# A change to a kernel

A Trainium2 kernel in raw Bass. Each change is traced through the code before it is run; then its result is given, and at the end why.

## The inputs

From the reference program:

~~~python
D_MODEL = 1024
BATCH = 1
SEQ = 512
DEPTH = 1
DEC_BATCH = 1
DEC_SEQ = 32
PAST_LEN = 1024
CHUNK = 64
Q_BLOCK = 128
EPS = 1e-6
GLA_HEADS = 4
GLA_DK = D_MODEL // 2 // GLA_HEADS
GLA_DV = D_MODEL // GLA_HEADS
GLA_RANK = 16
GLA_TAU = 16.0
GLA_CHUNK = 64
DIFF_HEADS = 8
DIFF_DH = D_MODEL // DIFF_HEADS // 2
DIFF_DV = 2 * DIFF_DH
N_GROUPS = 4
EXPERTS_PER_GROUP = 4
N_EXPERTS = N_GROUPS * EXPERTS_PER_GROUP
TOP_K = 2
D_EXPERT = 512
EXPERT_BLOCK = 128
GLA_QK = GLA_HEADS * GLA_DK
GLA_V = GLA_HEADS * GLA_DV
DIFF_QK = DIFF_HEADS * 2 * DIFF_DH
DIFF_V = DIFF_HEADS * DIFF_DV
IN_SIZES = (GLA_QK, GLA_QK, GLA_V, GLA_V, GLA_RANK, DIFF_QK, DIFF_QK, DIFF_V, D_MODEL, D_MODEL)
D_IN = sum(IN_SIZES)
kernel_name = "gla_diffattn_hmoe_streaming_step"
~~~

The reference program's inputs, by name, type and shape:

~~~text
x_prompt: float32 [1, 512, 1024]
x_sample: float32 [1, 32, 1024]
cache_k: float32 [1, 1, 1024, 8, 128]
cache_v: float32 [1, 1, 1024, 8, 128]
state_gla: float32 [1, 1, 4, 128, 256]
norm_mix: float32 [1, 1024]
w_in: float32 [1, 1024, 8208]
w_decay: float32 [1, 16, 512]
b_decay: float32 [1, 512]
gla_norm: float32 [1, 256]
w_proj_a: float32 [1, 1024, 1024]
lambda_q1: float32 [1, 64]
lambda_k1: float32 [1, 64]
lambda_q2: float32 [1, 64]
lambda_k2: float32 [1, 64]
diff_norm: float32 [1, 128]
w_proj_b: float32 [1, 1024, 1024]
w_out: float32 [1, 1024, 1024]
norm_ffn: float32 [1, 1024]
w_router_group: float32 [1, 1024, 4]
b_router_group: float32 [1, 4]
w_router_expert: float32 [1, 1024, 16]
b_router_expert: float32 [1, 16]
w_gate: float32 [1, 16, 1024, 512]
w_up: float32 [1, 16, 1024, 512]
w_down: float32 [1, 16, 512, 1024]
norm_final: float32 [1024]
~~~

## The kernel

This version passes the check below. Parts that the changes do not touch are left out, as marked.

~~~python
from contextlib import ExitStack
import concourse.bass as bass
from concourse import mybir
ALU = mybir.AluOpType
ACT = mybir.ActivationFunctionType
F32 = mybir.dt.float32
F16 = mybir.dt.float16
I32 = mybir.dt.int32
AX_X = mybir.AxisListType.X
P = 128
D = 1024
KC = D // P
TP = 512
TS = 32
NT = TP + TS
TILES = [(i * P, P) for i in range(TP // P)] + [(TP, TS)]
NTILE = len(TILES)
HALF = NT // 2
PAST = 1024
VBUF = 3
EPS = 1e-6
CHUNK = 64
GH, DK, DV = 4, 128, 256
RANK = 16
TAU = 16.0
NCH = TP // CHUNK + 1
DH, DVB = 8, 128
DQ = 64
LAM_INIT = 0.2
NG, EG = 4, 4
NE = NG * EG
FE = 512
CAP = 128
MORE = (NT - 1) // CAP
NOVF = 2 * NT // CAP
NBLK = NE + NOVF
BIG = 1e30
WC = 256
RING = 2
SPLIT = ("qa", "ka", "va", "ra", "ga", "qb", "kb", "vb", "gb")
F32R = mybir.dt.float32r
C_QA, C_KA, C_VA, C_RA, C_CODE = 0, 512, 1024, 2048, 3072
C_QB, C_KB, C_VB, C_GA, C_GB = 3088, 4112, 5136, 6160, 7184
# ... lines 44 to 69 left out
def build(nc, x_prompt, x_sample, cache_k, cache_v, state_gla, norm_mix, w_in, w_decay, b_decay, gla_norm, w_proj_a,
# ... lines 71 to 83 left out
    h2_rows = nc.dram_tensor("h2_rows", (NT, D), F32)
    y_rows = nc.dram_tensor("y_rows", (NBLK * CAP, D), F32)
    h2_rows, y_rows = h2_rows.ap(), y_rows.ap()
    ctx = ExitStack()
    with ctx:
        def sem(name):
            return ctx.enter_context(nc.semaphore(name))
        def sb(name, shape, dt=F32, stack=ctx):
            return stack.enter_context(nc.sbuf_tensor(name, shape, dt))
        ps = ctx.enter_context(nc.psum_tensor("ps", [P, 8, 512], F32))
# ... lines 94 to 120 left out
        S = sb("S", [P, 2, GH, DV], stack=low)
# ... lines 122 to 170 left out
        merge.close()
        dense.close()
        ex = ExitStack()
        wg = sb("wg", [P, 2, KC, FE], stack=ex)
        wu = sb("wu", [P, 2, KC, FE], stack=ex)
        wd = sb("wd", [P, 2, FE // P, D], stack=ex)
        xg = sb("xg", [P, 2, D], stack=ex)
        xgT = sb("xgT", [P, 2, KC, P], stack=ex)
        sg = sb("sg", [P, FE], stack=ex)
        hh = sb("hh", [P, 2, FE], stack=ex)
        hhT = sb("hhT", [P, FE // P, P], stack=ex)
        yo = sb("yo", [P, 2, D], stack=ex)
        x2 = sb("x2", [P, NTILE, D], stack=ex)
        gffn = sb("gffn", [P, D], stack=ex)
# ... lines 185 to 206 left out
        def rep(ap, axis, n):
            a = ap.unsqueeze(axis)
            shape = list(a.shape)
            shape[axis] = n
            return a.broadcast_to(shape)
        def after(eng, s, value):
            if not (isinstance(value, int) and value <= 0):
                eng.wait_ge(s, value)
# ... lines 215 to 217 left out
        def u_of(kind, nth, a, b):
            return next(u for u, d in enumerate(units) if (d["kind"], d["nth"], d["a"], d["b"]) == (kind, nth, a, b))
# ... lines 220 to 265 left out
        s_h2x, s_h2T, s_lgm, s_lg = sem("s_h2x"), sem("s_h2T"), sem("s_lgm"), sem("s_lg")
        s_gd, s_ge, s_ed, s_ee = sem("s_gd"), sem("s_ge"), sem("s_ed"), sem("s_ee")
        s_A, s_rank, s_oh, s_ohu, s_tok, s_slot = (sem(n) for n in ("s_A", "s_rank", "s_oh", "s_ohu", "s_tok", "s_slot"))
        s_wg, s_wu, s_wd = ([sem(f"s_{n}{i}") for i in range(2)] for n in ("wg", "wu", "wd"))
        s_xg = [sem("s_xg0"), sem("s_xg1")]
        s_xt, s_xtA, s_xtD, s_gu, s_sg, s_hh, s_at, s_hhT, s_dn, s_yA, s_yD = (
            sem(n) for n in ("s_xt", "s_xtA", "s_xtD", "s_gu", "s_sg", "s_hh", "s_at", "s_hhT", "s_dn", "s_yA", "s_yD"))
        s_yst = [sem("s_yst0"), sem("s_yst1")]
        s_zero = sem("s_zero")
        s_exdone = sem("s_exdone")
# ... lines 276 to 278 left out
        def hook(u, *what):
            hooks.setdefault(u, []).append(what)
# ... lines 281 to 294 left out
        def tile_ring(n):
            return ring[:, n % RING]
        def rows_of(dst, d, bank):
            a, cols = d["a"], slice(WC * d["nth"], WC * d["nth"] + WC)
            if a < NTILE - 1:
                return dst[:, a:a + 2, cols], ps[:, bank].rearrange("p (i n) -> p i n", n=WC)
            p0 = P - TS if d["tile"] in split_at else 0
            return dst[0:TS, a, cols], ps[p0:p0 + TS, bank, 0:WC]
        def emptied(eng, u):
            eng.wait_ge(s_ev[units[u]["eng"]], units[u]["count"])
        block = ctx.enter_context(nc.Block())
        @block.sync
        def _(sp):
            dram = {"w_in": w_in, "w_proj_a": w_proj_a, "w_proj_b": w_proj_b, "w_out": w_out}
            for n, (name, col) in enumerate(wtiles):
                if n - RING in split_at:
                    sp.wait_ge(s_lo, split_at[n - RING] + 1)
                elif n >= RING:
                    sp.wait_ge(s_unit, stage_units[n - RING][-1] + 1)
                src = dram[name][0, :, col:col + WC].rearrange("(c p) n -> p c n", p=P)
                sp.dma_start(ring[:, n % RING, :].rearrange("p (c n) -> p c n", c=KC), src).then_inc(s_w[n % RING], 16)
            sp.wait_ge(s_unit, last_unit + 1)
            def load_expert(e, slot):
                e1 = bass.ds(e, 1)
                sp.dma_start(wg[:, slot], w_gate[0, e1].rearrange("a (c p) n -> p (a c) n", p=P)).then_inc(s_wg[slot], 16)
                sp.dma_start(wu[:, slot], w_up[0, e1].rearrange("a (c p) n -> p (a c) n", p=P)).then_inc(s_wu[slot], 16)
                return w_down[0, e1].rearrange("a (c p) n -> p (a c) n", p=P)
            for e in range(2):
                src = load_expert(e, e)
                sp.dma_start(wd[:, e], src).then_inc(s_wd[e], 16)
            with sp.Fori(0, NE // 2 - 1) as it:
                for k in range(2):
                    sp.wait_ge(s_gu, it * 2 + (k + 1))
                    src = load_expert(it * 2 + (k + 2), k)
                    sp.wait_ge(s_dn, it * 2 + (k + 1))
                    sp.dma_start(wd[:, k], src).then_inc(s_wd[k], 16)
            sp.wait_ge(s_slot, 1)
            n_ovf = sp.value_load(ovi[0:1, 0:1], min_val=0, max_val=NOVF)
            for i in range(NOVF):
                e = sp.value_load(ovi[0:1, 1 + i:2 + i], min_val=0, max_val=NE - 1)
                with sp.If(n_ovf > i):
                    sp.wait_ge(s_gu, NE + i)
                    sp.wait_ge(s_dn, NE + i)
                    src = load_expert(e, 0)
                    sp.dma_start(wd[:, 0], src).then_inc(s_wd[0], 16)
            for i, (t0, n) in enumerate(TILES):
                sp.wait_ge(s_fo, i + 1)
                dst = y_prompt[0, t0:t0 + n] if i < NTILE - 1 else y_sample[0]
                sp.dma_start(dst, fo[0:n, i % 2]).then_inc(s_out[i % 2], 16)
            sp.wait_ge(s_out[0], 48)
            sp.wait_ge(s_out[1], 32)
            for i in range(2):
                sp.wait_ge(s_kst[i], 16 * ((NTILE + 1 - i) // 2))
                sp.wait_ge(s_h2st[i], 16 * ((NTILE + 1 - i) // 2))
            sp.wait_ge(s_vst, 32)
            sp.wait_ge(s_Sst, 32)
        @block.gpsimd
        def _(pool):
            steps = [0]
            def step(ins):
                steps[0] += 1
                ins.then_inc(s_pool, 1)
                pool.wait_ge(s_pool, steps[0])
# ... lines 358 to 405 left out
            def load_cache(h):
                pool.dma_start(kraw[:, h % 2], cache_k[0, 0, :, h, :].rearrange("(c p) d -> p c d", p=P)).then_inc(s_kc[h % 2], 16)
                if h >= VBUF:
                    pool.wait_ge(s_hpv, h - VBUF + 1)
                pool.dma_start(vc[:, h % VBUF], cache_v[0, 0, :, h, :].rearrange("(c p) d -> p c d", p=P)).then_inc(s_vc[h % VBUF], 16)
# ... lines 411 to 436 left out
            def rows_in(i):
                n = TILES[i][1]
                pool.wait_ge(s_h2, i + 1)
                pool.dma_start(h2_rows[TILES[i][0]:TILES[i][0] + n], h2[0:n, i % 2]).then_inc(s_h2st[i % 2], 16)
# ... lines 441 to 445 left out
            def gather(j, slot):
                pool.indirect_dma_start(xg[:, slot], None, h2_rows,
                                        bass.IndirectOffsetOnAxis(slot_i[:, j:j + 1], 0)).then_inc(s_xg[slot], 16)
# ... lines 449 to 467 left out
        def _(act):
            steps = [0]
            def step(ins):
                steps[0] += 1
                ins.then_inc(s_act, 1)
                act.wait_ge(s_act, steps[0])
# ... lines 474 to 499 left out
            def take_apart(n):
                k = split_at[n]
                act.wait_ge(s_w[n % RING], 16 * (n // RING + 1))
                if k >= 2:
                    act.wait_ge(s_unit, stage_units[split_tiles[k - 2]][-1] + 1)
                act.activation(w_hi[:, k % 2], tile_ring(n), ACT.Copy).then_inc(s_hi, 1)
# ... lines 506 to 559 left out
            def attention():
# ... lines 561 to 590 left out
                for g in range(2):
# ... lines 592 to 606 left out
                    for b in range(3):
# ... lines 608 to 612 left out
                        act.activation(pTs_v[0:rows, 4 * b:4 * b + nb].rearrange("p c q -> p (c q)"),
                                       ps[0:rows, 6 + b % 2, 0:nb * P], ACT.Copy).then_inc(s_spT, 1)
                    head_norm(TS, 0)
            def probs_out(k):
                w = P * (k % 4 + 1)
                act.wait_ge(s_px, k + 1)
                if k >= 2:
                    act.wait_ge(s_pvq, k - 1)
                act.activation(pT[:, k % 2, 0:w], ps[:, k % 2, 0:w], ACT.Copy).then_inc(s_pT, 1)
            take_apart(0)
            take_apart(1)
            for u, d in enumerate(units):
                if d["eng"] == "A":
# ... lines 626 to 629 left out
                    if d["token_major"]:
                        dst, src = rows_of({"va": va, "ra": ra, "vb": vb}[kind], d, bank)
                        act.activation(dst, src, ACT.Silu if kind == "ra" else ACT.Copy).then_inc(s_ev["A"], 1)
                    else:
                        f = WC // P * d["nth"] + a
# ... lines 635 to 637 left out
                        if kind in ("ga", "gb"):
                            act.activation(dst, ps[:, bank, 0:HALF], ACT.Sigmoid).then_inc(s_ev["A"], 1)
                        elif kind == "qb":
                            act.activation(dst, ps[:, bank, 0:HALF], ACT.Copy, scale=-DQ ** -0.5).then_inc(s_ev["A"], 1)
                        else:
                            act.activation(dst, ps[:, bank, 0:HALF], ACT.Copy).then_inc(s_ev["A"], 1)
                if d["last"] and d["tile"] + RING in split_at:
                    take_apart(d["tile"] + RING)
# ... lines 646 to 648 left out
            act.activation(rt[:, 0, 0:NTILE * NG], rt[:, 0, 0:NTILE * NG], ACT.Exp).then_inc(s_ge, 1)
            act.wait_ge(s_ed, 1)
            act.activation(rs[:, 8], rs[:, 8], ACT.Exp).then_inc(s_ee, 1)
            def x_out(e, slot):
                act.wait_ge(s_xt, e + 1)
                act.activation(xgT[:, slot, 0:4].rearrange("p c t -> p (c t)"), ps[:, 4], ACT.Copy).then_inc(s_xtA, 1)
            def silu(e):
                act.wait_ge(s_gu, e + 1)
                act.activation(sg[:], ps[:, 0], ACT.Silu).then_inc(s_sg, 1)
            def h_out(e):
                act.wait_ge(s_at, e + 1)
                act.activation(hhT[:].rearrange("p c t -> p (c t)"), ps[:, 2], ACT.Copy).then_inc(s_hhT, 1)
            def y_out(e, slot):
                act.wait_ge(s_dn, e + 1)
                act.activation(yo[:, slot, 0:512], ps[:, 6], ACT.Copy).then_inc(s_yA, 1)
                act.wait_ge(s_yA, e + 1)
                act.wait_ge(s_yD, e + 1)
            act.wait_ge(s_slot, 1)
            x_out(0, 0)
            silu(0)
            x_out(1, 1)
            def y_of(e):
                return y_rows[bass.ds(e * CAP, CAP)]
            def body(e, odd, last=False):
                act.wait_ge(s_hh, e)
                silu(e)
                after(act, s_dn, e - 1)
                h_out(e - 1)
                if not last:
                    act.wait_ge(s_gu, e)
                    x_out(e + 1, 1 - odd)
                after(act, s_yst[1 - odd], store_count(e - 1, 1 - odd))
                y_out(e - 1, 1 - odd)
                act.dma_start(y_of(e - 1), yo[:, 1 - odd]).then_inc(s_yst[1 - odd], 16)
            def store_count(e, slot):
                return (e - slot) * 8
            body(1, 1)
            body(2, 0)
            with act.Fori(1, NE // 2 - 1) as it:
                body(it * 2 + 1, 1)
                body(it * 2 + 2, 0)
            body(NE - 1, 1, last=True)
            act.wait_ge(s_dn, NE - 1)
            h_out(NE - 1)
            act.wait_ge(s_yst[1], store_count(NE - 1, 1))
            y_out(NE - 1, 1)
            act.dma_start(y_of(NE - 1), yo[:, 1]).then_inc(s_yst[1], 16)
            act.wait_ge(s_zero, 16 * NOVF)
            n_ovf = act.value_load(ovi[0:1, 0:1], min_val=0, max_val=NOVF)
            for i in range(NOVF):
                with act.If(n_ovf > i):
                    e = NE + i
                    x_out(e, 0)
                    silu(e)
                    h_out(e)
                    act.wait_ge(s_yst[0], 16 * (NE // 2 + i))
                    y_out(e, 0)
                    act.dma_start(y_rows[CAP * e:CAP * (e + 1)], yo[:, 0]).then_inc(s_yst[0], 16)
                    act.wait_ge(s_yst[0], 16 * (NE // 2 + i + 1))
            act.activation(stat[:, 60:61], eps[:], ACT.Copy).then_inc(s_exdone, 1)
            for i, (t0, n) in enumerate(TILES):
                act.wait_ge(s_f, 2 * (i + 1))
# ... lines 711 to 713 left out
        def _(pe):
            def transposes(ident_n, outs, done):
                for out, src in outs:
                    last = pe.transpose(out, src, ident[0:ident_n, 0:ident_n])
                last.then_inc(done, 1)
# ... lines 719 to 725 left out
            pe.wait_ge(s_hT, NTILE)
            def three_products(out, left, right, first, final):
                pe.matmul(out, left[0], right[0], start=first, stop=False)
                pe.matmul(out, left[0], right[1], start=False, stop=False)
                return pe.matmul(out, left[1], right[0], start=False, stop=final)
# ... lines 731 to 812 left out
            def attention():
# ... lines 814 to 817 left out
                def scores(k):
                    h, q = k // 4, k % 4
                    w, b = P * (q + 1), 3 + 2 * (k % 2)
                    if k >= 2:
                        pe.wait_ge(s_tt, 2 * (k - 1))
                    for a in range(2):
                        r = slice(DQ * a, DQ * a + DQ)
                        last = pe.matmul(ps[:, b + a, 0:w], qbT[r, h, P * q:P * q + P], kbT[r, h, 0:w], start=True, stop=True)
                    last.then_inc(s_scm, 1)
                def probs_t(k):
                    pe.wait_ge(s_pr, k + 1)
                    if k >= 2:
                        pe.wait_ge(s_pT, k - 1)
                    transposes(P, [(ps[:, k % 2, P * c:P * c + P], sc[:, k % 2, 0, P * c:P * c + P]) for c in range(k % 4 + 1)], s_px)
                def values(k):
                    h, q = k // 4, k % 4
                    bank = 2 + 5 * (h % 2)
                    pe.wait_ge(s_pT, k + 1)
                    if q == 0 and h >= 2:
                        pe.wait_ge(s_obT, h - 1)
                    for c in range(q + 1):
                        last = pe.matmul(ps[:, bank, DVB * q:DVB * q + DVB], pT[:, k % 2, P * c:P * c + P], vb[:, c, DVB * h:DVB * h + DVB],
                                         start=c == 0, stop=c == q)
                    last.then_inc(s_pvq, 1)
                def out_t(h):
                    pe.wait_ge(s_bo, h + 1)
                    bank = 2 + 5 * (h % 2)
                    transposes(P, [(ps[:, bank, P * q:P * q + P], ob[:, P * q:P * q + P]) for q in range(4)], s_bx)
                NK = 4 * DH
# ... lines 847 to 943 left out
            A = rt[:, 9].rearrange("p (i e) -> p i e", e=NE)
# ... lines 945 to 952 left out
            for i, (t0, n) in enumerate(TILES):
# ... lines 954 to 957 left out
                last.then_inc(s_tok, 1)
            def XT(e, slot, count):
                pe.wait_ge(s_xg[slot], count)
                transposes(P, [(ps[:, 4 + c // 4, P * (c % 4):P * (c % 4) + P], xg[:, slot, P * c:P * c + P]) for c in range(KC)], s_xt)
            def GU(e, slot, count):
                pe.wait_ge(s_xtA, e + 1)
                pe.wait_ge(s_xtD, e + 1)
                for w, s, bank in ((wg, s_wg, 0), (wu, s_wu, 1)):
                    pe.wait_ge(s[slot], count)
                    for c in range(KC):
                        last = pe.matmul(ps[:, bank], xgT[:, slot, c], w[:, slot, c], start=c == 0, stop=c == KC - 1)
                last.then_inc(s_gu, 1)
            def AT(e, slot):
                pe.wait_ge(s_hh, e + 1)
                transposes(P, [(ps[:, 2, P * c:P * c + P], hh[:, slot, P * c:P * c + P]) for c in range(FE // P)], s_at)
            def Dn(e, slot, count):
                pe.wait_ge(s_hhT, e + 1)
                pe.wait_ge(s_wd[slot], count)
                for b in range(2):
                    for c in range(FE // P):
                        last = pe.matmul(ps[:, 6 + b], hhT[:, c], wd[:, slot, c, 512 * b:512 * b + 512], start=c == 0, stop=c == FE // P - 1)
                last.then_inc(s_dn, 1)
            def count(e, slot):
                return (e - slot) * 8 + 16
            pe.wait_ge(s_slot, 1)
            XT(0, 0, 16)
            GU(0, 0, 16)
            XT(1, 1, 16)
            def body(e, odd, last=False):
                pe.wait_ge(s_hh, e)
                GU(e, odd, count(e, odd))
                AT(e - 1, 1 - odd)
                if not last:
                    XT(e + 1, 1 - odd, count(e + 1, 1 - odd))
                after(pe, s_yA, e - 1)
                after(pe, s_yD, e - 1)
                Dn(e - 1, 1 - odd, count(e - 1, 1 - odd))
            body(1, 1)
            body(2, 0)
            with pe.Fori(1, NE // 2 - 1) as it:
                body(it * 2 + 1, 1)
                body(it * 2 + 2, 0)
            body(NE - 1, 1, last=True)
            AT(NE - 1, 1)
            pe.wait_ge(s_yA, NE - 1)
            pe.wait_ge(s_yD, NE - 1)
            Dn(NE - 1, 1, count(NE - 1, 1))
            n_ovf = pe.value_load(ovi[0:1, 0:1], min_val=0, max_val=NOVF)
            for i in range(NOVF):
                with pe.If(n_ovf > i):
                    e, c = NE + i, 16 * (NE // 2 + i + 1)
                    pe.wait_ge(s_yA, e)
                    pe.wait_ge(s_yD, e)
                    XT(e, 0, c)
                    GU(e, 0, c)
                    AT(e, 0)
                    Dn(e, 0, c)
        @block.vector
        def _(dve):
            steps = [0]
            def step(ins):
                steps[0] += 1
                ins.then_inc(s_dve, 1)
                dve.wait_ge(s_dve, steps[0])
# ... lines 1022 to 1026 left out
            for i, (t0, n) in enumerate(TILES):
                dve.wait_ge(s_xsq, i + 1)
                step(dve.reciprocal(stat[0:n, 8 + i:9 + i], stat[0:n, 8 + i:9 + i]))
                dve.tensor_scalar(x0[0:n, i], x0[0:n, i], stat[0:n, 8 + i:9 + i], None, ALU.mult).then_inc(s_h, 1)
                dve.wait_ge(s_hx, i + 1)
                b = 4 + 2 * (i % 2)
# ... lines 1033 to 1041 left out
            dve.wait_ge(s_wc_hi, 1)
            dve.tensor_tensor(wc_lo[:, :, 0:RANK], w_code[:], wc_hi[:, :, 0:RANK].bitcast(F32), ALU.subtract).then_inc(s_wc, 1)
            dve.wait_ge(s_hT, NTILE)
            dve.wait_ge(s_const, 2)
            def take_apart(n):
                k = split_at[n]
                dve.wait_ge(s_hi, k + 1)
                dve.tensor_tensor(w_lo[:, k % 2], tile_ring(n), w_hi[:, k % 2].bitcast(F32), ALU.subtract).then_inc(s_lo, 1)
            def do(what, i=0):
                n = TILES[i][1] if i < NTILE else 0
# ... lines 1052 to 1135 left out
                def head_norm(n, k, bank):
                    dve.wait_ge(s_sqr, k + 1)
                    dve.tensor_reduce(stat[0:n, 24:28], ob[0:n].rearrange("p (q d) -> p q d", q=4), AX_X, ALU.add).then_inc(s_brs, 1)
                    dve.wait_ge(s_bsq, k + 1)
                    step(dve.reciprocal(stat[0:n, 36:40], stat[0:n, 28:32]))
                    if k:
                        dve.wait_ge(s_bx, k)
                    dve.tensor_tensor(ob[0:n].rearrange("p (q d) -> p q d", q=4), ps[0:n, bank].rearrange("p (q d) -> p q d", q=4),
                                      rep(stat[0:n, 36:40], 2, DVB), ALU.mult).then_inc(s_bo, 1)
                def head_out(k, bank, dst, src):
                    dve.wait_ge(s_bx, k + 1)
                    dve.tensor_scalar(dst, src, g_diff_s, None, ALU.mult).then_inc(s_obT, 1)
                def combine(k):
                    w = P * (k % 4 + 1)
                    st = att_st[:, k % 2]
                    dve.wait_ge(s_exp, k + 1)
                    step(dve.reciprocal(st[:, 4:6], st[:, 2:4]))
                    step(dve.tensor_tensor(st[:, 5:6], st[:, 5:6], lam[:, 4:5], ALU.mult))
                    step(dve.tensor_scalar(sc[:, k % 2, 1, 0:w], sc[:, k % 2, 1, 0:w], st[:, 5:6], None, ALU.mult))
                    dve.scalar_tensor_tensor(sc[:, k % 2, 0, 0:w], sc[:, k % 2, 0, 0:w], st[:, 4:5], sc[:, k % 2, 1, 0:w],
                                             ALU.mult, ALU.add).then_inc(s_pr, 1)
# ... lines 1157 to 1207 left out
                        dve.tensor_tensor(dst, src, dst, ALU.add).then_inc(s_ev["D"], 1)
                    elif d["token_major"]:
                        dst, src = rows_of({"va": va, "ra": ra, "vb": vb}[kind], d, bank)
                        dve.tensor_copy(dst, src).then_inc(s_ev["D"], 1)
# ... lines 1212 to 1217 left out
                            dve.tensor_tensor(mixT[:, f, cols], src, mixT[:, f, cols], ALU.mult).then_inc(s_ev["D"], 1)
# ... lines 1219 to 1221 left out
                            dve.tensor_tensor(mixT[:, f, cols], mixT[:, f, cols], tmpm[:, b], ALU.add).then_inc(s_ev["D"], 1)
                        elif kind == "qb":
                            dve.tensor_scalar(qbT[:, f, cols], src, -DQ ** -0.5, None, ALU.mult).then_inc(s_ev["D"], 1)
                        else:
                            dst = {"qa": fmA[:, f % 8, cols], "ka": fmA[:, (GH + f) % 8, cols], "kb": kbT[:, f, cols]}[kind]
                            dve.tensor_copy(dst, src).then_inc(s_ev["D"], 1)
                if d["last"] and d["tile"] + RING in split_at:
# ... lines 1229 to 1231 left out
            def t3d(k, n):
                return rt[:, k, 0:NTILE * n].rearrange("p (i e) -> p i e", e=n)
# ... lines 1234 to 1237 left out
            def first_of(values, best, n, equal, cand, low, out):
                step(dve.tensor_tensor(equal, values, rep(best, 2, n), ALU.is_equal))
                step(dve.tensor_scalar(cand, equal, -64.0, None, ALU.mult))
                step(dve.tensor_tensor(cand, cand, rep(iota_e[:, 0:n], 1, NTILE), ALU.add))
                step(dve.tensor_reduce(low, cand, AX_X, ALU.min))
                step(dve.tensor_tensor(out, cand, rep(low, 2, n), ALU.is_equal))
# ... lines 1244 to 1297 left out
            for i in range(NTILE):
# ... lines 1299 to 1303 left out
                if i >= 2:
                    dve.wait_ge(s_tok, i - 1)
                dve.tensor_tensor(onehot[:, i % 2], rep(iota_s[:], 1, NBLK), rep(rsel[:, i], 2, CAP), ALU.is_equal).then_inc(s_oh, 1)
            dve.wait_ge(s_tok, NTILE)
            dve.tensor_copy(slot_i[:], ps[:, 1, 0:NBLK]).then_inc(s_slot, 1)
            dve.wait_ge(s_slot, 1)
            def x_out(e, slot):
                dve.wait_ge(s_xt, e + 1)
                dve.tensor_copy(xgT[:, slot, 4:8].rearrange("p c t -> p (c t)"), ps[:, 5]).then_inc(s_xtD, 1)
            def gated(e, slot):
                dve.wait_ge(s_sg, e + 1)
                dve.tensor_tensor(hh[:, slot], ps[:, 1], sg[:], ALU.mult).then_inc(s_hh, 1)
            def y_out(e, slot):
                dve.wait_ge(s_dn, e + 1)
                dve.tensor_copy(yo[:, slot, 512:1024], ps[:, 7]).then_inc(s_yD, 1)
            def store_count(e, slot):
                return (e - slot) * 8
            def body(e, odd, last=False):
                after(dve, s_at, e - 1)
                gated(e, odd)
                if not last:
                    x_out(e + 1, 1 - odd)
                after(dve, s_yst[1 - odd], store_count(e - 1, 1 - odd))
                y_out(e - 1, 1 - odd)
            x_out(0, 0)
            gated(0, 0)
            x_out(1, 1)
            body(1, 1)
            body(2, 0)
            with dve.Fori(1, NE // 2 - 1) as it:
                body(it * 2 + 1, 1)
                body(it * 2 + 2, 0)
            body(NE - 1, 1, last=True)
            dve.wait_ge(s_yst[1], store_count(NE - 1, 1))
            y_out(NE - 1, 1)
            n_ovf = dve.value_load(ovi[0:1, 0:1], min_val=0, max_val=NOVF)
            for i in range(NOVF):
                with dve.If(n_ovf > i):
                    e = NE + i
                    x_out(e, 0)
                    gated(e, 0)
                    dve.wait_ge(s_yst[0], 16 * (NE // 2 + i))
                    y_out(e, 0)
            for i, (t0, n) in enumerate(TILES):
                dve.wait_ge(s_yg[i % 2], 32 * (i // 2 + 1))
                for k in range(2):
# ... lines 1350 to 1356 left out
_INS = ["x_prompt", "x_sample", "cache_k", "cache_v", "state_gla", "norm_mix", "w_in", "w_decay", "b_decay", "gla_norm",
        "w_proj_a", "lambda_q1", "lambda_k1", "lambda_q2", "lambda_k2", "diff_norm", "w_proj_b", "w_out", "norm_ffn",
        "w_router_group", "b_router_group", "w_router_expert", "b_router_expert", "w_gate", "w_up", "w_down", "norm_final"]
_OUTS = [(1, TP, D), (1, TS, D), (1, 1, TP, DH, 2 * DQ), (1, 1, TP, DH, DVB), (1, 1, GH, DK, DV),
         (1, 1, TS, DH, 2 * DQ), (1, 1, TS, DH, DVB), (1, 1, GH, DK, DV)]
def kernel(**inputs):
# ... lines 1363 to 1368 left out
    for name in _INS:
        a = _np.ascontiguousarray(inputs[name])
        arrays[f"in_{name}_dram"] = a
        args.append(nc.dram_tensor(f"in_{name}_dram", a.shape, _mybir.dt.from_np(a.dtype), kind="ExternalInput").ap())
    for i, shape in enumerate(_OUTS):
        args.append(nc.dram_tensor(f"out_{i}_dram", shape, F32, kind="ExternalOutput").ap())
# ... lines 1375 to 1378 left out
~~~

## The check

Each version is built for the chip and then run in the instruction-level simulator with its race detector on. The run must end, and the outputs must be finite and agree with the reference within bounds. A version can fail by a data race, a semaphore race, a deadlock, NaN or inf, wrong values, a read of memory that it has not written, or a refusal by the build. The simulator fills memory that was never written with NaN and refuses most reads of bytes that still belong to an earlier tile. The race detector takes semaphore waits and drains, with what follows from them, as order. Queue order serves between TensorE's matmuls and transposes, except in the row-tile case below; on another engine it does not order a compute instruction's write after an earlier compute instruction's read, whatever the distance. It also counts as data races, when nothing orders them, two engines on one PSUM bank and 32-partition quadrant, reads included; two matmuls from different row tiles of one tiling mode into one bank and quadrant; and two Pool instructions in which different Q7 cores both read or both write the same 16 partitions, the cores being counted from each operand's start partition. A wait on an engine's compute instruction covers its earlier compute instructions. Most reads of SBUF or PSUM bytes last written under another tensor's name are refused, padding included.

## Change 1, to the kernel above

~~~diff
--- before.py
+++ after.py
@@ -34,6 +34,7 @@
 MORE = (NT - 1) // CAP
 NOVF = 2 * NT // CAP
 NBLK = NE + NOVF
+PARTS, PART, PBUF = 6, KC * FE // 2, 3
 BIG = 1e30
 WC = 256
 RING = 2
@@ -171,14 +172,16 @@
         merge.close()
         dense.close()
         ex = ExitStack()
-        wg = sb("wg", [P, 2, KC, FE], stack=ex)
-        wu = sb("wu", [P, 2, KC, FE], stack=ex)
-        wd = sb("wd", [P, 2, FE // P, D], stack=ex)
+        raw = sb("raw", [P, PARTS, PART], stack=ex)
+        e_hi = sb("e_hi", [P, PBUF, PART], F32R, stack=ex)
+        e_lo = sb("e_lo", [P, PBUF, PART], F32R, stack=ex)
         xg = sb("xg", [P, 2, D], stack=ex)
-        xgT = sb("xgT", [P, 2, KC, P], stack=ex)
+        x_hi = sb("x_hi", [P, 2, KC, P], F32R, stack=ex)
+        x_lo = sb("x_lo", [P, 2, KC, P], F32R, stack=ex)
         sg = sb("sg", [P, FE], stack=ex)
         hh = sb("hh", [P, 2, FE], stack=ex)
-        hhT = sb("hhT", [P, FE // P, P], stack=ex)
+        hh_hi = sb("hh_hi", [P, FE // P, P], F32R, stack=ex)
+        hh_lo = sb("hh_lo", [P, FE // P, P], F32R, stack=ex)
         yo = sb("yo", [P, 2, D], stack=ex)
         x2 = sb("x2", [P, NTILE, D], stack=ex)
         gffn = sb("gffn", [P, D], stack=ex)
@@ -266,10 +269,14 @@
         s_h2x, s_h2T, s_lgm, s_lg = sem("s_h2x"), sem("s_h2T"), sem("s_lgm"), sem("s_lg")
         s_gd, s_ge, s_ed, s_ee = sem("s_gd"), sem("s_ge"), sem("s_ed"), sem("s_ee")
         s_A, s_rank, s_oh, s_ohu, s_tok, s_slot = (sem(n) for n in ("s_A", "s_rank", "s_oh", "s_ohu", "s_tok", "s_slot"))
-        s_wg, s_wu, s_wd = ([sem(f"s_{n}{i}") for i in range(2)] for n in ("wg", "wu", "wd"))
+        s_raw = [sem(f"s_raw{i}") for i in range(PARTS)]
+        s_ehi, s_elo = sem("s_ehi"), sem("s_elo")
+        s_part = sem("s_part")
         s_xg = [sem("s_xg0"), sem("s_xg1")]
-        s_xt, s_xtA, s_xtD, s_gu, s_sg, s_hh, s_at, s_hhT, s_dn, s_yA, s_yD = (
-            sem(n) for n in ("s_xt", "s_xtA", "s_xtD", "s_gu", "s_sg", "s_hh", "s_at", "s_hhT", "s_dn", "s_yA", "s_yD"))
+        s_xt, s_xhi, s_xlo = sem("s_xt"), sem("s_xhi"), sem("s_xlo")
+        s_sg, s_hh = sem("s_sg"), sem("s_hh")
+        s_at, s_hhi, s_hlo = sem("s_at"), sem("s_hhi"), sem("s_hlo")
+        s_y = sem("s_y")
         s_yst = [sem("s_yst0"), sem("s_yst1")]
         s_zero = sem("s_zero")
         s_exdone = sem("s_exdone")
@@ -300,6 +307,20 @@
                 return dst[:, a:a + 2, cols], ps[:, bank].rearrange("p (i n) -> p i n", n=WC)
             p0 = P - TS if d["tile"] in split_at else 0
             return dst[0:TS, a, cols], ps[p0:p0 + TS, bank, 0:WC]
+        def part_of(r, j):
+            if not isinstance(r, int):
+                return r * PARTS + (j - 2), (j + 1) % PBUF, j, r * 16 + (16 if j < 4 else 0)
+            seq = j if r == 0 else PARTS * r - 2 + j - (4 if r == NE else 0) if r <= NE else PARTS * (r - 1) + j
+            loads = r + (1 if j < 4 else 0) if r <= NE else r
+            return seq, seq % PBUF, j, 16 * loads
+        def third_after(r, j):
+            if isinstance(r, int) and r == 0:
+                return part_of(0, 3) if j == 0 else part_of(1, j - 1)
+            if j < 3:
+                return part_of(r, j + 3)
+            if isinstance(r, int) and r == NE - 1:
+                return part_of(NE, 4 + j - 3) if j < 5 else None
+            return part_of(r + 1, j - 3)
         def emptied(eng, u):
             eng.wait_ge(s_ev[units[u]["eng"]], units[u]["count"])
         block = ctx.enter_context(nc.Block())
@@ -314,29 +335,32 @@
                 src = dram[name][0, :, col:col + WC].rearrange("(c p) n -> p c n", p=P)
                 sp.dma_start(ring[:, n % RING, :].rearrange("p (c n) -> p c n", c=KC), src).then_inc(s_w[n % RING], 16)
             sp.wait_ge(s_unit, last_unit + 1)
-            def load_expert(e, slot):
-                e1 = bass.ds(e, 1)
-                sp.dma_start(wg[:, slot], w_gate[0, e1].rearrange("a (c p) n -> p (a c) n", p=P)).then_inc(s_wg[slot], 16)
-                sp.dma_start(wu[:, slot], w_up[0, e1].rearrange("a (c p) n -> p (a c) n", p=P)).then_inc(s_wu[slot], 16)
-                return w_down[0, e1].rearrange("a (c p) n -> p (a c) n", p=P)
-            for e in range(2):
-                src = load_expert(e, e)
-                sp.dma_start(wd[:, e], src).then_inc(s_wd[e], 16)
-            with sp.Fori(0, NE // 2 - 1) as it:
-                for k in range(2):
-                    sp.wait_ge(s_gu, it * 2 + (k + 1))
-                    src = load_expert(it * 2 + (k + 2), k)
-                    sp.wait_ge(s_dn, it * 2 + (k + 1))
-                    sp.dma_start(wd[:, k], src).then_inc(s_wd[k], 16)
+            def load_part(e, j):
+                w, n = ((w_gate, FE), (w_up, FE), (w_down, D))[j // 2]
+                c = PART // n
+                src = w[0, bass.ds(e, 1)].rearrange("a (c p) n -> p (a c) n", p=P)[:, c * (j % 2):c * (j % 2) + c]
+                sp.dma_start(raw[:, j].rearrange("p (c n) -> p c n", c=c), src).then_inc(s_raw[j], 16)
+            for j in range(PARTS):
+                load_part(0, j)
+            for j in range(4):
+                sp.wait_ge(s_elo, part_of(0, j)[0] + 1)
+                load_part(1, j)
+            with sp.Fori(2, NE) as r:
+                for j in (4, 5, 0, 1, 2, 3):
+                    before = part_of(r - 1, j)[0]
+                    sp.wait_ge(s_elo, before + 1)
+                    load_part(r if j < 4 else r - 1, j)
+            for j in (4, 5):
+                sp.wait_ge(s_elo, part_of(NE - 1, j)[0] + 1)
+                load_part(NE - 1, j)
             sp.wait_ge(s_slot, 1)
             n_ovf = sp.value_load(ovi[0:1, 0:1], min_val=0, max_val=NOVF)
             for i in range(NOVF):
                 e = sp.value_load(ovi[0:1, 1 + i:2 + i], min_val=0, max_val=NE - 1)
                 with sp.If(n_ovf > i):
-                    sp.wait_ge(s_gu, NE + i)
-                    sp.wait_ge(s_dn, NE + i)
-                    src = load_expert(e, 0)
-                    sp.dma_start(wd[:, 0], src).then_inc(s_wd[0], 16)
+                    sp.wait_ge(s_elo, PARTS * (NE + i))
+                    for j in range(PARTS):
+                        load_part(e, j)
             for i, (t0, n) in enumerate(TILES):
                 sp.wait_ge(s_fo, i + 1)
                 dst = y_prompt[0, t0:t0 + n] if i < NTILE - 1 else y_sample[0]
@@ -649,61 +673,75 @@
             act.activation(rt[:, 0, 0:NTILE * NG], rt[:, 0, 0:NTILE * NG], ACT.Exp).then_inc(s_ge, 1)
             act.wait_ge(s_ed, 1)
             act.activation(rs[:, 8], rs[:, 8], ACT.Exp).then_inc(s_ee, 1)
+            def part_hi(part):
+                if part:
+                    seq, buf, slot, loads = part
+                    act.wait_ge(s_raw[slot], loads)
+                    after(act, s_part, seq - (PBUF - 1))
+                    act.activation(e_hi[:, buf], raw[:, slot], ACT.Copy).then_inc(s_ehi, 1)
             def x_out(e, slot):
                 act.wait_ge(s_xt, e + 1)
-                act.activation(xgT[:, slot, 0:4].rearrange("p c t -> p (c t)"), ps[:, 4], ACT.Copy).then_inc(s_xtA, 1)
-            def silu(e):
-                act.wait_ge(s_gu, e + 1)
+                act.activation(x_hi[:, slot].rearrange("p c t -> p (c t)"), ps[:, 4:6].rearrange("p b n -> p (b n)"), ACT.Copy).then_inc(s_xhi, 1)
+            def silu(e, up):
+                act.wait_ge(s_part, up[0] + 1)
+                after(act, s_hh, e)
                 act.activation(sg[:], ps[:, 0], ACT.Silu).then_inc(s_sg, 1)
             def h_out(e):
                 act.wait_ge(s_at, e + 1)
-                act.activation(hhT[:].rearrange("p c t -> p (c t)"), ps[:, 2], ACT.Copy).then_inc(s_hhT, 1)
-            def y_out(e, slot):
-                act.wait_ge(s_dn, e + 1)
-                act.activation(yo[:, slot, 0:512], ps[:, 6], ACT.Copy).then_inc(s_yA, 1)
-                act.wait_ge(s_yA, e + 1)
-                act.wait_ge(s_yD, e + 1)
-            act.wait_ge(s_slot, 1)
-            x_out(0, 0)
-            silu(0)
-            x_out(1, 1)
+                act.activation(hh_hi[:].rearrange("p c t -> p (c t)"), ps[:, 2], ACT.Copy).then_inc(s_hhi, 1)
+            def y_out(e, slot, down):
+                act.wait_ge(s_part, down[0] + 1)
+                act.activation(yo[:, slot], ps[:, 6:8].rearrange("p b n -> p (b n)"), ACT.Copy).then_inc(s_y, 1)
+                act.wait_ge(s_y, e + 1)
+                act.dma_start(y_of(e), yo[:, slot]).then_inc(s_yst[slot], 16)
             def y_of(e):
                 return y_rows[bass.ds(e * CAP, CAP)]
-            def body(e, odd, last=False):
-                act.wait_ge(s_hh, e)
-                silu(e)
-                after(act, s_dn, e - 1)
-                h_out(e - 1)
-                if not last:
-                    act.wait_ge(s_gu, e)
-                    x_out(e + 1, 1 - odd)
-                after(act, s_yst[1 - odd], store_count(e - 1, 1 - odd))
-                y_out(e - 1, 1 - odd)
-                act.dma_start(y_of(e - 1), yo[:, 1 - odd]).then_inc(s_yst[1 - odd], 16)
             def store_count(e, slot):
                 return (e - slot) * 8
+            def body(r, odd, last=False):
+                part_hi(third_after(r, 0))
+                h_out(r - 1)
+                part_hi(third_after(r, 1))
+                if not last:
+                    x_out(r + 1, 1 - odd)
+                part_hi(third_after(r, 2))
+                part_hi(third_after(r, 3))
+                silu(r, part_of(r, 3))
+                part_hi(third_after(r, 4))
+                part_hi(third_after(r, 5))
+                after(act, s_yst[1 - odd], store_count(r - 1, 1 - odd))
+                y_out(r - 1, 1 - odd, part_of(r, 5))
+            for j in range(PBUF):
+                part_hi(part_of(0, j))
+            x_out(0, 0)
+            part_hi(third_after(0, 0))
+            x_out(1, 1)
+            for j in range(1, 4):
+                part_hi(third_after(0, j))
+            silu(0, part_of(0, 3))
             body(1, 1)
             body(2, 0)
             with act.Fori(1, NE // 2 - 1) as it:
                 body(it * 2 + 1, 1)
                 body(it * 2 + 2, 0)
             body(NE - 1, 1, last=True)
-            act.wait_ge(s_dn, NE - 1)
             h_out(NE - 1)
             act.wait_ge(s_yst[1], store_count(NE - 1, 1))
-            y_out(NE - 1, 1)
-            act.dma_start(y_of(NE - 1), yo[:, 1]).then_inc(s_yst[1], 16)
+            y_out(NE - 1, 1, part_of(NE, 5))
             act.wait_ge(s_zero, 16 * NOVF)
             n_ovf = act.value_load(ovi[0:1, 0:1], min_val=0, max_val=NOVF)
             for i in range(NOVF):
                 with act.If(n_ovf > i):
                     e = NE + i
                     x_out(e, 0)
-                    silu(e)
+                    for j in range(PARTS - 2):
+                        part_hi(part_of(e + 1, j))
+                    silu(e, part_of(e + 1, 3))
+                    for j in range(PARTS - 2, PARTS):
+                        part_hi(part_of(e + 1, j))
                     h_out(e)
                     act.wait_ge(s_yst[0], 16 * (NE // 2 + i))
-                    y_out(e, 0)
-                    act.dma_start(y_rows[CAP * e:CAP * (e + 1)], yo[:, 0]).then_inc(s_yst[0], 16)
+                    y_out(e, 0, part_of(e + 1, 5))
                     act.wait_ge(s_yst[0], 16 * (NE // 2 + i + 1))
             act.activation(stat[:, 60:61], eps[:], ACT.Copy).then_inc(s_exdone, 1)
             for i, (t0, n) in enumerate(TILES):
@@ -959,39 +997,50 @@
             def XT(e, slot, count):
                 pe.wait_ge(s_xg[slot], count)
                 transposes(P, [(ps[:, 4 + c // 4, P * (c % 4):P * (c % 4) + P], xg[:, slot, P * c:P * c + P]) for c in range(KC)], s_xt)
-            def GU(e, slot, count):
-                pe.wait_ge(s_xtA, e + 1)
-                pe.wait_ge(s_xtD, e + 1)
-                for w, s, bank in ((wg, s_wg, 0), (wu, s_wu, 1)):
-                    pe.wait_ge(s[slot], count)
-                    for c in range(KC):
-                        last = pe.matmul(ps[:, bank], xgT[:, slot, c], w[:, slot, c], start=c == 0, stop=c == KC - 1)
-                last.then_inc(s_gu, 1)
+            def GU(part, slot):
+                seq, buf, j, _ = part
+                pe.wait_ge(s_elo, seq + 1)
+                for i in range(KC // 2):
+                    c, w = KC // 2 * (j % 2) + i, slice(FE * i, FE * i + FE)
+                    last = three_products(ps[:, j // 2], (x_hi[:, slot, c], x_lo[:, slot, c]), (e_hi[:, buf, w], e_lo[:, buf, w]),
+                                          c == 0, c == KC - 1)
+                last.then_inc(s_part, 1)
             def AT(e, slot):
                 pe.wait_ge(s_hh, e + 1)
                 transposes(P, [(ps[:, 2, P * c:P * c + P], hh[:, slot, P * c:P * c + P]) for c in range(FE // P)], s_at)
-            def Dn(e, slot, count):
-                pe.wait_ge(s_hhT, e + 1)
-                pe.wait_ge(s_wd[slot], count)
-                for b in range(2):
-                    for c in range(FE // P):
-                        last = pe.matmul(ps[:, 6 + b], hhT[:, c], wd[:, slot, c, 512 * b:512 * b + 512], start=c == 0, stop=c == FE // P - 1)
-                last.then_inc(s_dn, 1)
+            def Dn(part):
+                seq, buf, j, _ = part
+                pe.wait_ge(s_elo, seq + 1)
+                for i in range(2):
+                    c = 2 * (j % 2) + i
+                    for b in range(2):
+                        w = slice(D * i + 512 * b, D * i + 512 * b + 512)
+                        last = three_products(ps[:, 6 + b], (hh_hi[:, c], hh_lo[:, c]), (e_hi[:, buf, w], e_lo[:, buf, w]),
+                                              c == 0, c == FE // P - 1)
+                last.then_inc(s_part, 1)
             def count(e, slot):
                 return (e - slot) * 8 + 16
-            pe.wait_ge(s_slot, 1)
             XT(0, 0, 16)
-            GU(0, 0, 16)
+            pe.wait_ge(s_xlo, 1)
+            GU(part_of(0, 0), 0)
+            GU(part_of(0, 1), 0)
             XT(1, 1, 16)
-            def body(e, odd, last=False):
-                pe.wait_ge(s_hh, e)
-                GU(e, odd, count(e, odd))
-                AT(e - 1, 1 - odd)
+            GU(part_of(0, 2), 0)
+            GU(part_of(0, 3), 0)
+            def body(r, odd, last=False):
+                pe.wait_ge(s_hh, r)
+                pe.wait_ge(s_xlo, r + 1)
+                GU(part_of(r, 0), odd)
+                AT(r - 1, 1 - odd)
+                GU(part_of(r, 1), odd)
                 if not last:
-                    XT(e + 1, 1 - odd, count(e + 1, 1 - odd))
-                after(pe, s_yA, e - 1)
-                after(pe, s_yD, e - 1)
-                Dn(e - 1, 1 - odd, count(e - 1, 1 - odd))
+                    XT(r + 1, 1 - odd, count(r + 1, 1 - odd))
+                GU(part_of(r, 2), odd)
+                GU(part_of(r, 3), odd)
+                after(pe, s_y, r - 1)
+                pe.wait_ge(s_hlo, r)
+                Dn(part_of(r, 4))
+                Dn(part_of(r, 5))
             body(1, 1)
             body(2, 0)
             with pe.Fori(1, NE // 2 - 1) as it:
@@ -999,19 +1048,23 @@
                 body(it * 2 + 2, 0)
             body(NE - 1, 1, last=True)
             AT(NE - 1, 1)
-            pe.wait_ge(s_yA, NE - 1)
-            pe.wait_ge(s_yD, NE - 1)
-            Dn(NE - 1, 1, count(NE - 1, 1))
+            pe.wait_ge(s_y, NE - 1)
+            pe.wait_ge(s_hlo, NE)
+            Dn(part_of(NE, 4))
+            Dn(part_of(NE, 5))
             n_ovf = pe.value_load(ovi[0:1, 0:1], min_val=0, max_val=NOVF)
             for i in range(NOVF):
                 with pe.If(n_ovf > i):
-                    e, c = NE + i, 16 * (NE // 2 + i + 1)
-                    pe.wait_ge(s_yA, e)
-                    pe.wait_ge(s_yD, e)
-                    XT(e, 0, c)
-                    GU(e, 0, c)
+                    e = NE + i
+                    pe.wait_ge(s_y, e)
+                    XT(e, 0, 16 * (NE // 2 + i + 1))
+                    pe.wait_ge(s_xlo, e + 1)
+                    for j in range(PARTS - 2):
+                        GU(part_of(e + 1, j), 0)
                     AT(e, 0)
-                    Dn(e, 0, c)
+                    pe.wait_ge(s_hlo, e + 1)
+                    for j in range(PARTS - 2, PARTS):
+                        Dn(part_of(e + 1, j))
         @block.vector
         def _(dve):
             steps = [0]
@@ -1307,43 +1360,57 @@
             dve.wait_ge(s_tok, NTILE)
             dve.tensor_copy(slot_i[:], ps[:, 1, 0:NBLK]).then_inc(s_slot, 1)
             dve.wait_ge(s_slot, 1)
+            def part_lo(part):
+                if part:
+                    seq, buf, slot, _ = part
+                    dve.wait_ge(s_ehi, seq + 1)
+                    dve.tensor_tensor(e_lo[:, buf], raw[:, slot], e_hi[:, buf].bitcast(F32), ALU.subtract).then_inc(s_elo, 1)
             def x_out(e, slot):
-                dve.wait_ge(s_xt, e + 1)
-                dve.tensor_copy(xgT[:, slot, 4:8].rearrange("p c t -> p (c t)"), ps[:, 5]).then_inc(s_xtD, 1)
+                dve.wait_ge(s_xhi, e + 1)
+                dve.tensor_tensor(x_lo[:, slot].rearrange("p c t -> p (c t)"), ps[:, 4:6].rearrange("p b n -> p (b n)"),
+                                  x_hi[:, slot].bitcast(F32).rearrange("p c t -> p (c t)"), ALU.subtract).then_inc(s_xlo, 1)
             def gated(e, slot):
                 dve.wait_ge(s_sg, e + 1)
                 dve.tensor_tensor(hh[:, slot], ps[:, 1], sg[:], ALU.mult).then_inc(s_hh, 1)
-            def y_out(e, slot):
-                dve.wait_ge(s_dn, e + 1)
-                dve.tensor_copy(yo[:, slot, 512:1024], ps[:, 7]).then_inc(s_yD, 1)
-            def store_count(e, slot):
-                return (e - slot) * 8
-            def body(e, odd, last=False):
-                after(dve, s_at, e - 1)
-                gated(e, odd)
+            def h_out(e):
+                dve.wait_ge(s_hhi, e + 1)
+                dve.tensor_tensor(hh_lo[:].rearrange("p c t -> p (c t)"), ps[:, 2],
+                                  hh_hi[:].bitcast(F32).rearrange("p c t -> p (c t)"), ALU.subtract).then_inc(s_hlo, 1)
+            def body(r, odd, last=False):
+                part_lo(third_after(r, 0))
+                h_out(r - 1)
+                part_lo(third_after(r, 1))
                 if not last:
-                    x_out(e + 1, 1 - odd)
-                after(dve, s_yst[1 - odd], store_count(e - 1, 1 - odd))
-                y_out(e - 1, 1 - odd)
+                    x_out(r + 1, 1 - odd)
+                part_lo(third_after(r, 2))
+                part_lo(third_after(r, 3))
+                gated(r, odd)
+                part_lo(third_after(r, 4))
+                part_lo(third_after(r, 5))
             x_out(0, 0)
+            part_lo(third_after(0, 0))
+            x_out(1, 1)
+            for j in range(1, 4):
+                part_lo(third_after(0, j))
             gated(0, 0)
-            x_out(1, 1)
             body(1, 1)
             body(2, 0)
             with dve.Fori(1, NE // 2 - 1) as it:
                 body(it * 2 + 1, 1)
                 body(it * 2 + 2, 0)
             body(NE - 1, 1, last=True)
-            dve.wait_ge(s_yst[1], store_count(NE - 1, 1))
-            y_out(NE - 1, 1)
+            h_out(NE - 1)
             n_ovf = dve.value_load(ovi[0:1, 0:1], min_val=0, max_val=NOVF)
             for i in range(NOVF):
                 with dve.If(n_ovf > i):
                     e = NE + i
                     x_out(e, 0)
+                    for j in range(PARTS - 2):
+                        part_lo(part_of(e + 1, j))
                     gated(e, 0)
-                    dve.wait_ge(s_yst[0], 16 * (NE // 2 + i))
-                    y_out(e, 0)
+                    for j in range(PARTS - 2, PARTS):
+                        part_lo(part_of(e + 1, j))
+                    h_out(e)
             for i, (t0, n) in enumerate(TILES):
                 dve.wait_ge(s_yg[i % 2], 32 * (i // 2 + 1))
                 for k in range(2):
~~~

### Trace

1. The diff, hunk by hunk.
- Constants: `PARTS, PART, PBUF = 6, 2048, 3`.
- SBUF: `wg`, `wu`, `wd` become `raw`, `e_hi`, `e_lo`; `xgT` becomes `x_hi`/`x_lo`; `hhT` becomes `hh_hi`/`hh_lo`.
- Semaphores: `s_wg/s_wu/s_wd/s_gu/s_dn/s_xtA/s_xtD/s_hhT/s_yA/s_yD` go; `s_raw[6]`, `s_ehi`, `s_elo`, `s_part`, `s_xhi`, `s_xlo`, `s_hhi`, `s_hlo`, `s_y` come.
- Helpers `part_of` and `third_after` give (sequence, buffer, slot, load count).
- SP: weights are loaded as parts, refilled on `s_elo`.
- ScalarE: `part_hi`, x_out over banks 4-5, h_out, y_out over banks 6-7, a new prologue; its `s_slot` wait goes.
- TensorE: `GU` and `Dn` by part with `three_products`; its `s_slot` wait goes.
- VectorE: `part_lo`, lo parts of x and hh, a new prologue; y_out goes.

2. Space. `raw` is 6*2048*4 = 49152 bytes per partition, `e_hi` and `e_lo` 24576 each, in all 98304. The removed `wg`, `wu` and `wd` were 32768 each, also 98304. `x_hi`/`x_lo` add 8192 over `xgT`, and `hh_hi`/`hh_lo` add 2048 over `hhT`, so growth is 10 KiB. The rest of the allocation is left out, so no total can be formed.

3. Numbering in `part_of`. For r=0, j=0..3 gives seq 0..3. For r=1, `PARTS * r - 2 + j` gives 4..9. For r=15 it gives 88..93. For r=16 and j=4,5 the extra -4 gives 94 and 95. The sequence is dense. For a register r, `(j + 1) % PBUF` equals (6r-2+j) mod 3. Loads: r=1, j=0 gives 32, the second load of slot 0; r=1, j=4 gives 16, expert 0's down part. For r=16, j=4 gives 256, the sixteenth load. Numbering is sound.

4. `third_after` should name the part three places later. (0,0) gives part_of(0,3), seq 3. (0,1) gives part_of(1,0), seq 4, and (0,3) gives seq 6. (1,0) gives part_of(1,3), seq 7. At (15,3) it gives part_of(16,4), seq 94, and at (15,5) it gives None, which `if part` skips. Therefore a consumer that walks `third_after` from (0,0) begins at seq 3, and seqs 0, 1 and 2 must be handled separately.

5. Who handles seqs 0, 1, 2? On ScalarE: `for j in range(PBUF): part_hi(part_of(0, j))`. The guard `after(act, s_part, seq - (PBUF - 1))` has values -2, -1 and 0, so nothing is waited on but `s_raw` 0..2 at 16. SP issues these loads without an `s_elo` wait. After them `s_ehi` is 3.

6. On VectorE the new prologue after `dve.wait_ge(s_slot, 1)` reads: `x_out(0, 0)`, `part_lo(third_after(0, 0))`, `x_out(1, 1)`, then `third_after(0, 1..3)`, then `gated(0, 0)`. There is no loop over `part_of(0, j)` for j in 0..2. Could one sit in an omitted line? `part_lo` is defined by this diff directly above `x_out`, and all code between it and the prologue is printed, so no earlier call to it is possible. Parts 0..2 thus get no low half in `e_lo`, and `s_elo` stays 0 until the part with seq 3.

7. Trace the first trips.
- VectorE: `x_out(0, 0)` waits `s_xhi` >= 1, and that comes from ScalarE's `x_out(0, 0)` after TensorE's XT(0). Then `s_xlo` is 1. Next `part_lo(third_after(0, 0))` has seq 3: `dve.wait_ge(s_ehi, seq + 1)` needs `s_ehi` >= 4.
- ScalarE: after its three parts (`s_ehi` = 3) and `x_out(0, 0)`, `part_hi(third_after(0, 0))` has seq 3, loads 16. `s_raw[3]` reaches 16, since all six slots of expert 0 are loaded unconditionally. Then `after(act, s_part, 1)` needs `s_part` >= 1.
- TensorE: XT(0,0,16), `pe.wait_ge(s_xlo, 1)` is met, then `GU(part_of(0, 0), 0)` executes `pe.wait_ge(s_elo, 0 + 1)`, needing `s_elo` >= 1. Only after its matmuls does `last.then_inc(s_part, 1)` raise `s_part`.
- SP: after the six loads, `sp.wait_ge(s_elo, part_of(0, 0)[0] + 1)` also needs `s_elo` >= 1.

8. Is there another source for any of the three? `s_elo` is raised only in `part_lo`, `s_part` only in `GU` and `Dn`, `s_ehi` only in `part_hi`. VectorE needs the fourth `s_ehi`, ScalarE needs the first `s_part`, TensorE needs the first `s_elo`, which is VectorE's. The ring closes. The Trainium skill's architecture page says each engine has its own instruction stream and that engines synchronize only through semaphores; no later instruction of these streams can pass a wait that blocks its stream. The stop does not depend on timing.

9. Correction to step 7's worry about arrival there: the path needs `s_xg[0]` from the gather, whose surrounding Pool lines are partly left out. Should that not arrive, TensorE would block even earlier, so this does not free the ring.

10. Could a race come first? ScalarE without its `s_slot` wait writes `e_hi` while routing runs. That 96 KiB begins where the old weights began; the write follows `s_raw`, whose loads follow `sp.wait_ge(s_unit, last_unit + 1)`, which preceded the old DMA writes into the same region. TensorE without `s_slot` writes banks 4 and 5 in XT, after `s_xg[0]`; the gather reads `slot_i`, whose producer raises `s_slot`, though Pool's wait for it lies in omitted lines. Bank 0 or 1 is not touched before the stop.

11. Would the build refuse first? `x_hi` is written as F32R by a ScalarE copy from banks 4 and 5; `x_lo` is a `tensor_tensor` with one PSUM input, which meets the PSUM page's limit of one. `e_hi` is F32R written from SBUF `raw`, as `w_hi` is written from `tile_ring(n)`. Matmul outputs stay within one bank of 512 fp32. Operands appear legal.

12. Weighing. The missing low halves of parts 0..2 would also yield unwritten `e_lo` reads if TensorE could run on, but TensorE stops at its first `GU`. The certain and first event on every schedule is that ScalarE, VectorE and TensorE wait on each other at seq 3, with SP behind them. The forecast is a hang.

Verdict before the run: it deadlocks (chance of passing: 2 in 100).

### Result

The version deadlocked.

~~~text
DeadlockException: Deadlock detected!
simulate(): machine quiescent with 54 timeline(s) still parked — deadlock:
  core 0 I-10226: parked on SemWait { wait: SyncWait { sync_type: semaphore, id: 217, ant_name: Some("s_ehi"), wait_mode: sem_ge_imm, wait_value: Some(4), wait_reg: None }, receive_overhead_ns: 7 }
  core 0 I-146: parked on SemWait { wait: SyncWait { sync_type: semaphore, id: 218, ant_name: Some("s_elo"), wait_mode: sem_ge_imm, wait_value: Some(1), wait_reg: None }, receive_overhead_ns: 0 }
  core 0 I-1588: parked on SemWait { wait: SyncWait { sync_type: semaphore, id: 219, ant_name: Some("s_part"), wait_mode: sem_ge_imm, wait_value: Some(1), wait_reg: None }, receive_overhead_ns: 8 }
[cut]
~~~

## Trying a fix

Step 7 found this ring. `s_ehi` parked at 4 is VectorE's wait for seq 3, `s_part` at 1 is ScalarE's guard, and `s_elo` at 1 is a wait of TensorE or SP. VectorE's prologue must supply `part_lo` for seqs 0 to 2, before its first `third_after`.

~~~diff
--- before.py
+++ after.py
@@ -1388,4 +1388,6 @@
                 part_lo(third_after(r, 4))
                 part_lo(third_after(r, 5))
+            for j in range(PBUF):
+                part_lo(part_of(0, j))
             x_out(0, 0)
             part_lo(third_after(0, 0))
~~~

`s_ehi` reaches 3 without any matmul, so the loop raises `s_elo` to 3; the first GU can then raise `s_part`, and seq 3 follows. Counts stay dense to 95, and an overflow block starts at 96, as SP's wait expects. Reuse of `e_lo` follows the `s_part` guard through `s_ehi`. The remaining risk is a race or an ordering slip against left-out Pool lines, now that two `s_slot` waits are gone. Chance of passing: 87 in 100.

The patched version passed the check.

The pass confirms the cause: VectorE's three missing `part_lo` calls held the ring, and no second fault showed in the check; the patched version was not run on a chip. The patch cures the fault, since it also writes the low halves that `GU` reads. It gives up no part of the change. The loop could also stand between `x_out(0, 0)` and `part_lo(third_after(0, 0))`. The forecast's risk rested on left-out Pool lines.

## Why change 1 failed

The rule comes from the code: a semaphore wait holds until an increment arrives, and in the failing version each increment lies behind another of the waits. In the earlier kernel `GU` waited on the weights' DMA semaphores `s_wg` and `s_wu` directly, so VectorE owed it no low half. A chip would be expected to hang as well, since by the Trainium skill's architecture page engines run their own streams and synchronize only through semaphores.

The trace in hindsight. Steps 5 to 8 decided it, and they hold. The numbers of steps 2, 3, 4, 5 and 7 recount correctly.

Step 9 is false in "step 7's worry": step 7 states no worry and takes XT(0) as reached. Step 10 is false as written in "Bank 0 or 1 is not touched before the stop": `dve.tensor_copy(slot_i[:], ps[:, 1, 0:NBLK])` reads bank 1 before VectorE's wait. Its "That 96 KiB" is also wrong for `e_hi`, which is 24 KiB per partition; 96 KiB is `raw`, `e_hi` and `e_lo` together. Step 12's "at seq 3" holds for ScalarE and VectorE only; TensorE stops at sequence 0, as step 7 has it.

Steps 9 and 10 rest partly on left-out Pool lines. The `s_ehi` wait for 4 shows that VectorE passed `x_out(0, 0)`, so the gather arrived. The unwritten `e_lo` that step 12 adds has the same cause, and the patched version writes those parts. Its pass also answers the doubts about space and the build in steps 2 and 11.

To carry over. When the steps of a pipelined loop work some number of parts ahead on an engine, check that the work of that stage on the first parts, which those steps skip, is done somewhere before its first consumer needs it. Then trace the first semaphore counts through the engines that wait on one another.
